# Two-layer trunk: bidirectional HGRN2 and Mamba mixers, each with gated feed-forward

A Trainium2 kernel in Tile, and a series of changes to it. Each change is traced through the code, then its result is given.

The kernel keeps the residual stream in eight SBUF tiles `h` and multiplies by the weights in split precision: each operand of such a product is a `F32R` high part plus a low part, and `mm3` issues three matmuls. Weights are queued in `plan` by `want`, loaded by DMA, split by `halves` into the four-slot tags `whi` and `wlo`, and handed out by `take`, which expects keys in plan order. In each mixer `weave` pulls projection work from a `fill` generator, counts its yielded units, and resumes the per-head or per-group `mix` generators at listed unit times; the PE order is the code order there. PSUM has three `pp` slots, used mostly for projections, and five `pm` slots, used mostly for the rest. Tile derives all semaphores and slot waits from the reads and writes of each tile.

## The inputs

The reference program's inputs, by name, type and shape:

~~~text
x: float32 [1, 512, 1024]
norm1_w: float32 [2, 1024]
norm2_w: float32 [2, 1024]
a_w_in: float32 [1, 1024, 5120]
a_lb_logits: float32 [3, 1024]
a_norm_w: float32 [1, 128]
a_w_out: float32 [1, 1024, 1024]
b_w_in: float32 [1, 1024, 6208]
b_conv_w: float32 [1, 5, 4096]
b_conv_b: float32 [1, 4096]
b_dt_bias: float32 [1, 2, 32]
b_a_log: float32 [1, 2, 32]
b_d_skip: float32 [1, 32]
b_norm_w: float32 [1, 2048]
b_w_out: float32 [1, 2048, 1024]
ffn_w_in: float32 [2, 1024, 5632]
ffn_conv_w: float32 [2, 3, 2816]
ffn_conv_b: float32 [2, 2816]
ffn_w_out: float32 [2, 2816, 1024]
final_norm_w: float32 [1024]
~~~

## The kernel

This version passes the check below.

~~~python
from collections import deque
from contextlib import ExitStack
import concourse.bass as bass
import concourse.tile as tile
from concourse import mybir
from concourse._compat import with_exitstack
from concourse.masks import make_identity
F32 = mybir.dt.float32
F32R = mybir.dt.float32r
I32 = mybir.dt.int32
U8 = mybir.dt.uint8
AF = mybir.ActivationFunctionType
ALU = mybir.AluOpType
PSUM = bass.MemoryType.PSUM
DRAM = bass.MemoryType.DRAM
P = 128
T = 512
NB = T // P
D = 1024
ND = D // P
EPS = 1e-6
HGH = 8
DI = 2048
NG = 8
NH = 32
DFF = 2816
NFF = DFF // P
FHALF = (12, 10)
MAMBA = [(c[0], int(c[1:])) for c in "p0 z0 p1 z1 p2 z2 o2 p3 z3 o2 p4 z4 o2 p5 z5 o2 p6 z6 p7 z7 o8".split()]
STEPS = (35, 44, 45, 50, 53, 57, 61, 66, 71, 74, 77, 80, 88)
LATE = {0: 18}
DTCOL = 64
SZ = 3
ARTANH = (0.11619523831039165, 0.1085165786592581, 0.14296291676788242, 0.19999850679099573, 0.33333333668798704)
def fl(t):
    return t.rearrange("p a b -> p (a b)")
def view(ap, offset, dims):
    return bass.AP(tensor=ap.tensor, offset=ap.offset + offset, ap=[ap.ap[0], *dims])
@with_exitstack
def tile_trunk(ctx: ExitStack, tc: tile.TileContext, x, norm1_w, norm2_w, a_w_in, a_lb_logits, a_norm_w, a_w_out,
               b_w_in, b_conv_w, b_conv_b, b_dt_bias, b_a_log, b_d_skip, b_norm_w, b_w_out,
               ffn_w_in, ffn_conv_w, ffn_conv_b, ffn_w_out, final_norm_w, out):
    nc = tc.nc
    V, A, G, PE = nc.vector, nc.scalar, nc.gpsimd, nc.tensor
    cst = ctx.enter_context(tc.tile_pool(name="cst", bufs=1))
    wp = ctx.enter_context(tc.tile_pool(name="wp", bufs=2))
    ps = ctx.enter_context(tc.tile_pool(name="ps", bufs=3, space=PSUM))
    dram = ctx.enter_context(tc.tile_pool(name="dram", bufs=1, space=DRAM))
    def proj_ps():
        return ps.tile([P, T], F32, tag="pp", name="pp", bufs=3)
    def misc_ps():
        return ps.tile([P, T], F32, tag="pm", name="pm", bufs=5)
    ident = cst.tile([P, P], F32, name="ident")
    make_identity(nc, ident)
    ones = cst.tile([P, P], F32, name="ones")
    V.memset(ones, 1.0)
    nhalf = cst.tile([P, NB], F32, name="nhalf")
    A.activation(nhalf, ones[:, 0:NB], AF.Copy, scale=-0.5)
    h = [cst.tile([P, T], F32, name=f"h{d}") for d in range(ND)]
    uhi = [cst.tile([P, T], F32R, name=f"uhi{d}") for d in range(ND)]
    ulo = [cst.tile([P, T], F32R, name=f"ulo{d}") for d in range(ND)]
    rbc = cst.tile([P, T], F32, name="rbc")
    ssum = cst.tile([P, T], F32, name="ssum")
    rtok = cst.tile([P, NB], F32, name="rtok")
    masks = {}
    colp = cst.tile([P, 4, P], F32, name="colp")
    coln = cst.tile([P, 16], F32, name="coln")
    dtbias = cst.tile([P, 1], F32, name="dtbias")
    nega = cst.tile([P, 1], F32, name="nega")
    lb = cst.tile([P, 8], F32, name="lb")
    olb = cst.tile([P, 8], F32, name="olb")
    W_N1 = (4, 0)
    def col(w, i):
        return (coln if w[0] == 4 else colp[:, w[0], :])[:, w[1] + i:w[1] + i + 1]
    def pv(p):
        return p.rearrange("p (a b) -> p a b", b=P)
    def bmask(m):
        return m.unsqueeze(1).to_broadcast([P, NB, P])
    plan, ready = deque(), deque()
    def want(key, parts, nk):
        for k0 in range(0, nk, 4):
            plan.append((key, [x[k0 * P:min(nk, k0 + 4) * P] for x in parts]))
    def want_out(key, w_out, k0, nk):
        for c in range(4):
            want((key, c), [w_out[k0 * P:(k0 + nk) * P, c * 256:(c + 1) * 256]], nk)
    def load(parts):
        nk = parts[0].shape[0] // P
        raw = wp.tile([P, 4, 256], F32, tag="raw", name="raw", bufs=3)
        c0 = 0
        for src in parts:
            n = src.shape[1]
            nc.sync.dma_start(raw[:, :nk, c0:c0 + n], src.rearrange("(k p) c -> p k c", p=P))
            c0 += n
        return raw, nk, c0
    def halves(raw, nk, c0):
        hi = wp.tile([P, 4, 256], F32R, tag="whi", name="whi", bufs=4)
        lo = wp.tile([P, 4, 256], F32R, tag="wlo", name="wlo", bufs=4)
        r = raw[:, :nk, :c0]
        A.copy(hi[:, :nk, :c0], r)
        V.tensor_tensor(lo[:, :nk, :c0], r, hi[:, :nk, :c0].bitcast(F32), ALU.subtract)
        return hi, lo
    def fetch(n):
        while plan and len(ready) < n:
            k, parts = plan.popleft()
            ready.append((k, halves(*load(parts))))
    def take(key, ahead=2):
        got = []
        while (ready or plan) and (ready[0][0] if ready else plan[0][0]) == key:
            if not ready:
                k, parts = plan.popleft()
                ready.append((k, halves(*load(parts))))
            got.append(ready.popleft()[1])
        assert got, key
        fetch(ahead)
        def part(i, k, c0, n=P):
            return got[k // 4][i][:, k % 4, c0:c0 + n]
        return part
    def mm3(dst, lhi, llo, rhi, rlo, start, stop):
        PE.matmul(dst, lhi, rhi, start=start, stop=False)
        PE.matmul(dst, lhi, rlo, start=False, stop=False)
        PE.matmul(dst, llo, rhi, start=False, stop=stop)
    def proj_ch(p, w, c0):
        yield from proj_chs([(p, w, c0)])
    def proj_chs(ps):
        for k in range(ND):
            for p, w, c0 in ps:
                mm3(p, w(0, k, c0), w(1, k, c0), uhi[k], ulo[k], k == 0, k == ND - 1)
            if k % 2:
                yield 2 * len(ps)
    def proj_tok(p, w, blks):
        for i, b in enumerate(blks):
            bs = slice(b * P, b * P + P)
            for k in range(ND):
                mm3(p[:, i * 256:(i + 1) * 256], uhi[k][:, bs], ulo[k][:, bs], w(0, k, 0, 256), w(1, k, 0, 256),
                    k == 0, k == ND - 1)
                if k % 4 == 3:
                    yield 2
    def weave(fill, jobs, t=0):
        todo = sorted(((t, i) for i, (_, times) in enumerate(jobs) for t in times), reverse=True)
        for c in fill:
            t += c
            while todo and todo[-1][0] <= t:
                next(jobs[todo.pop()[1]][0], None)
        while todo:
            next(jobs[todo.pop()[1]][0], None)
    def even(a, b, n):
        return [a + (b - a) * i / n for i in range(n)]
    def run(g):
        for _ in g:
            pass
    def prep(d, w, tmp):
        split(d, w, h[d])
        squares(d, tmp)
    def split(d, w, src):
        A.activation(uhi[d], src, AF.Copy, scale=col(w, d))
        V.scalar_tensor_tensor(ulo[d], src, col(w, d), uhi[d].bitcast(F32), ALU.mult, ALU.subtract)
    def squares(d, tmp):
        if d == 0:
            A.activation(ssum, h[d], AF.Square)
        else:
            sq = tmp.tile([P, T], F32, tag="pr", name="sq", bufs=2)
            A.activation(sq, h[d], AF.Square)
            V.tensor_tensor(ssum, ssum, sq, ALU.add)
    def stats(tmp, bc=True):
        pst = misc_ps()
        for b in range(NB):
            PE.matmul(pst[:, b:b + 1], ssum[:, b * P:(b + 1) * P], ones[:, 0:1], start=True, stop=True)
        scales(tmp, pst[:, 0:NB], bc)
    def scales(tmp, sums, bc=True):
        ms = tmp.tile([P, NB], F32, tag="ms", name="ms", bufs=2)
        V.tensor_scalar(ms, sums, 1.0 / D, EPS, ALU.mult, ALU.add)
        G.tensor_tensor(rtok, ms, nhalf, ALU.pow)
        if bc:
            dg = tmp.tile([P, T], F32, tag="pr", name="dg", bufs=2)
            for b in range(NB):
                V.tensor_scalar(dg[:, b * P:(b + 1) * P], ident, rtok[:, b:b + 1], None, ALU.mult)
            pb = misc_ps()
            PE.matmul(pb, ones, dg, start=True, stop=True)
            A.copy(rbc, pb)
    def out_proj(key, yhi, ylo, after):
        nk = len(yhi)
        for c in range(4):
            w = take((key, c))
            for i in range(2):
                d = 2 * c + i
                p = proj_ps()
                for k in range(nk):
                    mm3(p, w(0, k, i * P), w(1, k, i * P), yhi[k], ylo[k], k == 0, k == nk - 1)
                    if k % 2:
                        yield 2
                V.tensor_tensor(h[d], h[d], p, ALU.add)
                if after is not None:
                    after(d)
    w_in = a_w_in[0]
    for j in range(HGH // 2):
        for i in range(5):
            want(("a", j, i), [w_in[:, 1024 * i + 256 * j:1024 * i + 256 * (j + 1)]], ND)
    want_out("ao0", a_w_out[0], 0, 6)
    want_out("ao1", a_w_out[0], 6, 2)
    def want_ffn(l):
        w_in, f = ffn_w_in[l], 0
        for n in FHALF:
            for f0 in range(f, f + n, 2):
                want((l, "g", f0), [w_in[:, f0 * P:f0 * P + 256]], ND)
                want((l, "v", f0), [w_in[:, DFF + f0 * P:DFF + f0 * P + 256]], ND)
            want_out((l, f), ffn_w_out[l], f, n)
            f += n
    want_ffn(0)
    w_in = b_w_in[0]
    nout = 0
    for step in MAMBA:
        g = step[1]
        if step[0] == "p":
            want(("bc", g), [w_in[:, 4096 + P * g:4096 + P * (g + 1)], w_in[:, 5120 + P * g:5120 + P * (g + 1)]], ND)
            if g == 0:
                want("dt", [w_in[:, 6144:6208]] * 2, ND)
            want(("x", g), [w_in[:, 2048 + 256 * g:2048 + 256 * (g + 1)]], ND)
        elif step[0] == "z":
            want(("z", g), [w_in[:, 256 * g:256 * (g + 1)]], ND)
        else:
            for n in range(g):
                k, c = min(nout // 4 * 2, 6), nout % 4
                k1 = min(k + 2, 7)
                want((("bo", k), c), [b_w_out[0][2 * k * P:2 * k1 * P, c * 256:(c + 1) * 256]], 2 * (k1 - k))
                nout += 1
    assert nout == 16
    want_out(("bo", 7), b_w_out[0], 14, 2)
    want_ffn(1)
    xp_ctx = ExitStack()
    ip = xp_ctx.enter_context(tc.tile_pool(name="inp", bufs=1, reuse_waits="tile"))
    xt = ip.tile([P, 4, NB, 256], F32, name="xt")
    rows = ip.tile([P, 4, P], F32, name="rows")
    n1 = ip.tile([16, P], F32, name="n1")
    nc.scalar.dma_start(n1, norm1_w.rearrange("l (d p) -> (l d) p", p=P))
    def load_x(c):
        nc.sync.dma_start(xt[:, c], x[0, :, c * 256:(c + 1) * 256].rearrange("(b p) f -> p b f", p=P))
    def rowload(g, r, src):
        n = src.shape[0]
        nc.sync.dma_start(rows[r:r + n, g, :], src)
        return (g, r)
    load_x(0)
    parts = [plan.popleft()[1] for _ in range(4)]
    raws = [None] * 4
    raws[0] = load(parts[0])
    load_x(1)
    raws[2] = load(parts[2])
    load_x(2)
    load_x(3)
    raws[1] = load(parts[1])
    W_LB = rowload(0, 24, a_lb_logits.rearrange("l (d p) -> (l d) p", p=P))
    W_N2 = rowload(0, 0, norm2_w.rearrange("l (d p) -> (l d) p", p=P))
    W_FN = rowload(0, 16, final_norm_w.rearrange("(d p) -> d p", p=P))
    W_AN = rowload(0, 48, a_norm_w)
    W_BN = rowload(0, 49, b_norm_w.rearrange("l (d p) -> (l d) p", p=P))
    W_CB = rowload(0, 65, b_conv_b.rearrange("l (d p) -> (l d) p", p=P))
    cw = b_conv_w[0].rearrange("k (d p) -> (k d) p", p=P)
    rowload(1, 0, cw[0:P])
    rowload(2, 0, cw[P:160])
    fw = ffn_conv_w.rearrange("l k (d p) -> l (k d) p", p=P)
    W_FW = [rowload(2, 32, fw[0]), rowload(3, 0, fw[1])]
    W_FB = rowload(3, 66, ffn_conv_b.rearrange("l (d p) -> (l d) p", p=P))
    for r in (0, 64):
        nc.sync.dma_start(dtbias[r:r + 64], b_dt_bias[0].rearrange("a (b c) -> (a b) c", c=1))
        nc.sync.dma_start(nega[r:r + 64], b_a_log[0].rearrange("a (b c) -> (a b) c", c=1))
    raws[3] = load(parts[3])
    def convcol(tap, i):
        return colp[:, 1 + tap // 4, (tap % 4) * 32 + i:(tap % 4) * 32 + i + 1]
    def first_masks():
        si = ip.tile([P, P], I32, name="si")
        ti = ip.tile([P, P], I32, name="ti")
        G.iota(si, pattern=[[0, P]], base=0, channel_multiplier=1)
        G.iota(ti, pattern=[[1, P]], base=0, channel_multiplier=0)
        xf = ip.tile([P, P], F32, name="xf")
        ge = ip.tile([P, P], F32, name="ge")
        V.tensor_tensor(mU, si, ti, ALU.is_le)
        V.tensor_tensor(si, si, ti, ALU.bitwise_xor)
        V.tensor_copy(xf, si)
        masks[0] = cst.tile([P, P], U8, name="m0")
        V.tensor_scalar(masks[0], xf, 0.0, None, ALU.is_equal)
        for m in (2, 4, 8, 16, 32):
            masks[m] = cst.tile([P, P], U8, name=f"m{m}")
            V.tensor_scalar(ge, xf, float(m), None, ALU.is_ge)
            V.scalar_tensor_tensor(masks[m], xf, float(2 * m), ge, ALU.is_lt, ALU.mult)
    def params():
        for g, n in enumerate((97, 128, 98, 110)):
            pt = misc_ps()
            PE.transpose(pt[:, :n], rows[:n, g, :], ident[:n, :n])
            V.tensor_copy(colp[:, g, :n], pt[:, :n])
        l0, l1, l2 = (colp[:, 0, W_LB[1] + 8 * i:W_LB[1] + 8 * i + 8] for i in range(3))
        lmx = ip.tile([P, 8], F32, name="lmx")
        lex = ip.tile([P, 3, 8], F32, name="lex")
        lsm = ip.tile([P, 8], F32, name="lsm")
        V.tensor_tensor(lmx, l0, l1, ALU.max)
        V.tensor_tensor(lmx, lmx, l2, ALU.max)
        for i, l in enumerate((l0, l1, l2)):
            V.tensor_tensor(lex[:, i, :], l, lmx, ALU.subtract)
        yield
        A.activation(fl(lex), fl(lex), AF.Exp)
        A.activation(nega, nega, AF.Exp)
        V.tensor_scalar(nega, nega, -1.0, None, ALU.mult)
        V.tensor_tensor(lsm, lex[:, 0, :], lex[:, 1, :], ALU.add)
        V.tensor_tensor(lsm, lsm, lex[:, 2, :], ALU.add)
        V.reciprocal(lsm, lsm)
        V.tensor_tensor(lb, lex[:, 0, :], lsm, ALU.mult)
        V.tensor_scalar(olb, lb, -1.0, 1.0, ALU.mult, ALU.add)
    px = {}
    def come(*ds):
        for d in ds:
            px[d] = misc_ps()
            for b in range(NB):
                PE.transpose(px[d][:, b * P:(b + 1) * P], xt[:, d // 2, b, (d % 2) * P:(d % 2 + 1) * P], ident)
    def stay(*ds):
        for d in ds:
            V.tensor_copy(h[d], px[d])
    first = [proj_ps(), proj_ps(), proj_ps(), misc_ps()]
    def first_products(t, k0, nk, w):
        for k in range(k0, k0 + nk):
            for i in range(2):
                ws = slice(i * P, (i + 1) * P)
                mm3(first[2 * t + i], w[0][:, k % 4, ws], w[1][:, k % 4, ws], uhi[k], ulo[k], k == 0, k == ND - 1)
    mU = cst.tile([P, P], U8, name="mU")
    with tc.manual_schedule(engines={mybir.EngineType.PE, mybir.EngineType.DVE, mybir.EngineType.Activation}):
        pt = misc_ps()
        for _ in range(16):
            PE.transpose(pt[:, P:2 * P], ident, ident)
        first_masks()
        PE.transpose(pt[:, :16], n1, ident[:16, :16])
        V.tensor_copy(coln, pt[:, :16])
        come(0, 1, 2, 3)
        split(0, W_N1, px[0])
        split(1, W_N1, px[1])
        w = halves(*raws[0])
        first_products(0, 0, 2, w)
        stay(0, 1)
        come(4, 5)
        split(2, W_N1, px[2])
        split(3, W_N1, px[3])
        first_products(0, 2, 2, w)
        stay(2, 3)
        come(6, 7)
        w = halves(*raws[2])
        split(4, W_N1, px[4])
        split(5, W_N1, px[5])
        first_products(1, 0, 4, w)
        stay(4, 5)
        w = halves(*raws[1])
        split(6, W_N1, px[6])
        split(7, W_N1, px[7])
        first_products(0, 4, 4, w)
        stay(6, 7)
        w = halves(*raws[3])
        fetch(2)
        sq = ip.tile([P, 4, 256], F32, name="sq")
        sqs = ip.tile([P, NB], F32, name="sqs")
        for b in range(NB):
            A.activation(sq, xt[:, :, b, :], AF.Square, accum_out=sqs[:, b:b + 1])
        lower = params()
        next(lower)
        first_products(1, 4, 2, w)
        scales(ip, sqs)
        run(lower)
        first_products(1, 6, 2, w)
        fetch(4)
    xp_ctx.close()
    def hgrn2():
        st = ExitStack()
        pool = st.enter_context(tc.tile_pool(name="hg", bufs=1, reuse_waits="tile"))
        yhi = [pool.tile([P, T], F32R, name=f"yhi{i}") for i in range(HGH)]
        ylo = [pool.tile([P, T], F32R, name=f"ylo{i}") for i in range(HGH)]
        def t2k(tag, bufs, name=None):
            return pool.tile([P, T], F32, tag=tag, name=name or tag, bufs=bufs)
        heads = {}
        def proj_pair(j):
            q, F = [], []
            if j > 0:
                wq = take(("a", j, 0))
            for i in range(2):
                if j == 0:
                    p = first[i]
                else:
                    p = proj_ps()
                    yield from proj_ch(p, wq, i * P)
                t = t2k("pr", 2)
                V.tensor_tensor(t, p, rbc, ALU.mult)
                s = t2k("sg_", 1)
                A.activation(s, t, AF.Sigmoid)
                q.append(t2k("q", 3))
                V.tensor_tensor(q[i], t, s, ALU.mult)
                F.append(pool.tile([P, 2, T], F32, tag="F", name="F", bufs=2))
            def gate(i, dr, w, p=None):
                if p is None:
                    p = proj_ps()
                    yield from proj_ch(p, w, i * P)
                t = t2k("pr", 2)
                V.tensor_tensor(t, p, rbc, ALU.mult)
                A.activation(t, t, AF.Sigmoid)
                hd = 2 * j + i
                V.tensor_scalar(F[i][:, dr, :], t, olb[:, hd:hd + 1], lb[:, hd:hd + 1], ALU.mult, ALU.add)
            wf = take(("a", j, 1)) if j > 0 else None
            for i in range(2):
                yield from gate(i, 0, wf, first[2 + i] if j == 0 else None)
            wb = take(("a", j, 2))
            for i in range(2):
                yield from gate(i, 1, wb)
            g = []
            v = pool.tile([P, NB, 256], F32, tag="v", name="v", bufs=2)
            for i in range(2):
                heads[2 * j + i] = (q[i], F[i], v, g)
            wv = take(("a", j, 3))
            for c in range(2):
                p = proj_ps()
                yield from proj_tok(p, wv, (2 * c, 2 * c + 1))
                for b in range(2):
                    A.activation(v[:, 2 * c + b, :], p[:, b * 256:(b + 1) * 256], AF.Copy,
                                 scale=rtok[:, 2 * c + b:2 * c + b + 1])
            wg = take(("a", j, 4))
            for i in range(2):
                p = proj_ps()
                yield from proj_ch(p, wg, i * P)
                t = t2k("pr", 2)
                V.tensor_tensor(t, p, rbc, ALU.mult)
                s = t2k("sg_", 1)
                A.activation(s, t, AF.Sigmoid)
                g.append(t2k("g", 3))
                V.tensor_tensor(g[i], t, s, ALU.mult)
        def mix(hd):
            q, F, v, g = heads[hd]
            i = hd % 2
            KF, QB, QF, KB = range(4)
            kq = pool.tile([P, 4, T], F32, tag="kq", name="kq", bufs=2)
            A.activation(kq[:, KF, :], F[:, 0, :], AF.Copy, scale=-1.0, bias=1.0)
            A.activation(kq[:, KB, :], F[:, 1, :], AF.Copy, scale=-1.0, bias=1.0)
            V.tensor_tensor(kq[:, QF, :], q, F[:, 0, :], ALU.mult)
            V.tensor_tensor(kq[:, QB, :], q, F[:, 1, :], ALU.mult)
            at0 = t2k("at0", 2)
            diag = pv(at0)
            ks = t2k("km", 2)
            V.tensor_tensor(ks, kq[:, KF, :], kq[:, KB, :], ALU.add)
            p0 = misc_ps()
            for b in range(NB):
                bs = slice(b * P, b * P + P)
                PE.matmul(p0[:, bs], ks[:, bs], q[:, bs], start=True, stop=True)
            yield
            tot = F
            m = 1
            while m < P:
                n2 = T // (2 * m)
                if m < 64:
                    km = t2k("km", 2)
                    A.copy(km.rearrange("p (a b c) -> p a b c", b=2, c=m),
                           view(kq, 0, [[2 * m, n2], [3 * T + m, 2], [1, m]]))
                    pl = misc_ps()
                    for b in range(NB):
                        bs = slice(b * P, b * P + P)
                        qm = view(kq, T + b * P, [[2 * m, P // (2 * m)], [T + m, 2], [1, m]])
                        PE.matmul(pl[:, bs], km[:, bs], qm, start=True, stop=True)
                    if m == 1:
                        A.copy(diag, pv(pl))
                        V.copy_predicated(diag, bmask(masks[0]), pv(p0))
                    else:
                        V.copy_predicated(diag, bmask(masks[m]), pv(pl))
                else:
                    pl = misc_ps()
                    for b in range(NB):
                        PE.matmul(pl[0:64, b * P + 64:b * P + 128], kq[:, KF, b * P:b * P + 64],
                                  kq[:, QF, b * P + 64:b * P + 128], start=True, stop=True)
                        PE.matmul(pl[64:128, b * P:b * P + 64], kq[:, KB, b * P + 64:b * P + 128],
                                  kq[:, QB, b * P:b * P + 64], start=True, stop=True)
                    A.copy(pv(at0[0:64])[:, :, 64:128], pv(pl[0:64])[:, :, 64:128])
                    A.copy(pv(at0[64:128])[:, :, 0:64], pv(pl[64:128])[:, :, 0:64])
                w = T // m
                def tv(half):
                    return view(tot, half, [[w, 2], [2, n2], [0, m]])
                qk2 = view(kq, QF * T + m, [[T, 2], [2 * m, n2], [1, m]])
                kq1 = view(kq, 0, [[T, 2], [2 * m, n2], [1, m]])
                V.tensor_tensor(qk2, qk2, tv(0), ALU.mult)
                V.tensor_tensor(kq1, kq1, tv(1), ALU.mult)
                nt = pool.tile([P, 2, n2], F32, tag=f"tot{m}", name=f"tot{m}", bufs=2 if m > 2 else 1)
                V.tensor_tensor(nt, view(tot, 0, [[w, 2], [2, n2]]), view(tot, 1, [[w, 2], [2, n2]]), ALU.mult)
                tot = nt
                m *= 2
                yield
            kt, blocks = [], ((0, 1, 2), (3, 2, 1))
            for a, bl in zip((KF, KB), blocks):
                pl = misc_ps()
                for n, b in enumerate(bl):
                    PE.transpose(pl[:, n * P:(n + 1) * P], kq[:, a, b * P:(b + 1) * P], ident)
                kt.append(pool.tile([P, 3 * P], F32, tag="kt", name="kt", bufs=2))
                A.copy(kt[-1], pl[:, 0:3 * P])
            yield
            states = {}
            for dr, bl in enumerate(blocks):
                pl = misc_ps()
                for n, b in enumerate(bl):
                    PE.matmul(pl[:, n * P:(n + 1) * P], kt[dr][:, n * P:(n + 1) * P], v[:, b, i * P:(i + 1) * P],
                              start=True, stop=True)
                sd = pool.tile([P, 3, P], F32, tag="sd", name="sd", bufs=2)
                A.copy(sd[:, 0, :], pl[:, 0:P])
                for n in (1, 2):
                    V.scalar_tensor_tensor(sd[:, n, :], sd[:, n - 1, :], tot[:, dr, bl[n]:bl[n] + 1],
                                           pl[:, n * P:(n + 1) * P], ALU.mult, ALU.add)
                for n, b in enumerate(bl):
                    states[dr, b + 1 - 2 * dr] = sd[:, n, :]
            yield
            yield
            po = misc_ps()
            for t in range(NB):
                ts = slice(t * P, (t + 1) * P)
                parts = [(at0[:, ts], v[:, t, i * P:(i + 1) * P])]
                parts += [(kq[:, a, ts], states[dr, t]) for dr, a in ((0, QF), (1, QB)) if (dr, t) in states]
                for n, (l, r) in enumerate(parts):
                    PE.matmul(po[:, ts], l, r, start=n == 0, stop=n == len(parts) - 1)
            on = t2k("on", 1)
            ss = pool.tile([P, NB], F32, tag="ss", name="ss", bufs=2)
            for t in range(NB):
                A.activation(on[:, t * P:(t + 1) * P], po[:, t * P:(t + 1) * P], AF.Square, accum_out=ss[:, t:t + 1])
            V.tensor_scalar(ss, ss, 1.0 / P, EPS, ALU.mult, ALU.add)
            rs = pool.tile([P, NB], F32, tag="rs", name="rs", bufs=2)
            G.tensor_tensor(rs, ss, nhalf, ALU.pow)
            for t in range(NB):
                A.activation(on[:, t * P:(t + 1) * P], po[:, t * P:(t + 1) * P], AF.Copy, scale=rs[:, t:t + 1])
            yield
            pt = misc_ps()
            for t in range(NB):
                PE.transpose(pt[:, t * P:(t + 1) * P], on[:, t * P:(t + 1) * P], ident)
            y = t2k("y", 1)
            V.scalar_tensor_tensor(y, pt, col(W_AN, 0), g[i], ALU.mult, ALU.mult)
            A.copy(yhi[hd], y)
            V.tensor_tensor(ylo[hd], y, yhi[hd].bitcast(F32), ALU.subtract)
            yield
        def fill():
            for j in range(HGH // 2):
                yield from proj_pair(j)
            yield from out_proj("ao0", yhi[:6], ylo[:6], None)
        jobs = [(mix(i), even(*w, 13)) for i, w in enumerate((
            (50, 128), (90, 170), (132, 208), (170, 248), (215, 287), (248, 312), (291, 350), (314, 368)))]
        with tc.manual_schedule(engines={mybir.EngineType.PE}):
            weave(fill(), jobs, 32)
        run(out_proj("ao1", yhi[6:], ylo[6:], lambda d: prep(d, (W_N2[0], W_N2[1]), pool)))
        stats(pool)
        st.close()
    def ffn(l, after, fin):
        st = ExitStack()
        pool = st.enter_context(tc.tile_pool(name="ffn", bufs=1, reuse_waits="tile"))
        gp = [pool.tile([P, T + 2], F32, name=f"gp{i}") for i in range(2)]
        for g in gp:
            V.memset(g[:, 0:1], 0.0)
            V.memset(g[:, T + 1:T + 2], 0.0)
        def gate(f, p):
            g = gp[f % 2]
            V.tensor_tensor(g[:, 1:T + 1], p, rbc, ALU.mult)
            c = pool.tile([P, T], F32, tag="c", name="c", bufs=2)
            A.activation(c, g[:, 0:T], AF.Identity, scale=col(W_FW[l], f), bias=col(W_FB, l * NFF + f))
            for k in (1, 2):
                V.scalar_tensor_tensor(c, g[:, k:k + T], col(W_FW[l], k * NFF + f), c, ALU.mult, ALU.add)
            s = pool.tile([P, T], F32, tag="s", name="s", bufs=3)
            A.activation(s, c, AF.Silu)
            V.tensor_tensor(s, s, rbc, ALU.mult)
            return s
        def val(s, p):
            V.tensor_tensor(s, s, p, ALU.mult)
            yh = pool.tile([P, T], F32R, tag="yh", name="yh", bufs=13)
            yl = pool.tile([P, T], F32R, tag="yl", name="yl", bufs=13)
            A.copy(yh, s)
            V.tensor_tensor(yl, s, yh.bitcast(F32), ALU.subtract)
            return yh, yl
        def proj(w, i):
            p = proj_ps()
            run(proj_ch(p, w, i * P))
            return p
        f = 0
        for n, aft in zip(FHALF, (None, lambda d: after(d, pool))):
            ys = []
            f0 = f
            while f < f0 + n:
                wg = take((l, "g", f))
                if f == 0:
                    wv = take((l, "v", f))
                    pg, pv = [proj_ps(), proj_ps()], [misc_ps(), misc_ps()]
                    run(proj_chs([(p, w, i * P) for pair, w in ((pg, wg), (pv, wv)) for i, p in enumerate(pair)]))
                    gs = [gate(f + i, pg[i]) for i in range(2)]
                else:
                    gs = [gate(f + i, proj(wg, i)) for i in range(2)]
                    wv = take((l, "v", f))
                    pv = [None, None]
                for i in range(2):
                    ys.append(val(gs[i], proj(wv, i) if pv[i] is None else pv[i]))
                f += 2
            run(out_proj((l, f0), [y[0] for y in ys], [y[1] for y in ys], aft))
        fin(pool)
        st.close()
    def mamba():
        st = ExitStack()
        pool = st.enter_context(tc.tile_pool(name="mb", bufs=1, reuse_waits="tile"))
        NR = 2 * NH
        H = T // 2
        def t2k(tag, bufs):
            return pool.tile([P, T], F32, tag=tag, name=tag, bufs=bufs)
        col_t = pool.tile([P, NB, NR], F32, name="col_t")
        ec_t = pool.tile([P, NB, NR], F32, name="ec_t")
        dec_t = pool.tile([P, NB, NR], F32, name="dec_t")
        dt_t = pool.tile([P, NB, NR], F32, name="dt_t")
        al_b = pool.tile([P, NR, NB], F32, name="al_b")
        dsk = pool.tile([P, NH], F32, name="dsk")
        ac_d = dram.tile([NR, T], F32, name="ac_d")
        al_d = dram.tile([NR, NB], F32, name="al_d")
        nc.gpsimd.dma_start(dsk, b_d_skip.to_broadcast([P, NH]))
        xp = [pool.tile([P, T + 4], F32, name=f"xp{i}") for i in range(2)]
        for t in xp:
            V.memset(t[:, 0:2], 0.0)
            V.memset(t[:, T + 2:T + 4], 0.0)
        def conv(p, i, ch, tag, bufs):
            t = xp[i % 2]
            V.tensor_tensor(t[:, 2:T + 2], p, rbc, ALU.mult)
            c = t2k(tag, bufs)
            A.activation(c, t[:, 0:T], AF.Identity, scale=convcol(0, ch), bias=col(W_CB, ch))
            for k in range(1, 5):
                V.scalar_tensor_tensor(c, t[:, k:k + T], convcol(k, ch), c, ALU.mult, ALU.add)
            A.activation(c, c, AF.Silu)
            return c
        def r128(tag, bufs=2):
            return t2k(tag, bufs)[:, 0:H]
        def steps(x1):
            bias, na = dtbias, nega
            e, s, s2, acc = r128("sz", SZ), r128("th", 1), r128("pr"), r128("E1")
            V.tensor_scalar(x1, x1, bias, None, ALU.add)
            A.activation(e, x1, AF.Abs)
            A.activation(e, e, AF.Exp, scale=-1.0)
            V.tensor_scalar(s, e, 2.0, None, ALU.add)
            V.reciprocal(s, s)
            V.tensor_tensor(s, s, e, ALU.mult)
            V.tensor_tensor(s2, s, s, ALU.mult)
            V.tensor_scalar(acc, s2, ARTANH[0], None, ALU.mult)
            for k in ARTANH[1:]:
                V.scalar_tensor_tensor(acc, acc, k, s2, ALU.add, ALU.mult)
            V.scalar_tensor_tensor(s, acc, 1.0, s, ALU.add, ALU.mult)
            V.tensor_scalar(x1, x1, 0.0, None, ALU.max)
            dt = r128("E0")
            V.scalar_tensor_tensor(dt, s, 2.0, x1, ALU.mult, ALU.add)
            la, cu = r128("R", 4), r128("R", 4)
            V.tensor_scalar(la, dt, na, None, ALU.mult)
            V.tensor_scalar(e, dt, 1e-38, None, ALU.max)
            A.activation(e, e, AF.Ln)
            al = pool.tile([P, 2], F32, name="al")
            for r0 in range(0, P, NR):
                fw, bw = slice(r0, r0 + NH), slice(r0 + NH, r0 + NR)
                for b in range(2):
                    bs = slice(b * P, (b + 1) * P)
                    V.tensor_tensor_scan(cu[fw, bs], ones[fw], la[fw, bs], 0.0, ALU.mult, ALU.add)
                    rev = [[-1, P]]
                    V.tensor_tensor_scan(view(cu[bw], b * P + P - 1, rev), ones[bw], view(la[bw], b * P + P - 1, rev),
                                         0.0, ALU.mult, ALU.add)
                V.tensor_copy(al[fw], view(cu[fw], P - 1, [[P, 2]]))
                V.tensor_copy(al[bw], view(cu[bw], 0, [[P, 2]]))
            for i in range(2):
                nc.sync.dma_start(ac_d[:, i * H:(i + 1) * H], cu[i * NR:(i + 1) * NR])
                nc.sync.dma_start(al_d[:, 2 * i:2 * i + 2], al[i * NR:(i + 1) * NR])
            nc.sync.dma_start(al_b, al_d.rearrange("(o a) b -> o a b", o=1).to_broadcast([P, NR, NB]))
            V.tensor_tensor(e, e, cu, ALU.subtract)
            yield
            for src, dst, fn in ((cu, ec_t, AF.Exp), (e, col_t, AF.Copy), (dt, dt_t, AF.Copy)):
                pt = misc_ps()
                for b in range(2):
                    PE.transpose(pt[:, b * P:(b + 1) * P], src[:, b * P:(b + 1) * P], ident)
                A.activation(dst.rearrange("p (i b) r -> p b i r", b=2),
                             pt[:, 0:T // 2].rearrange("p (b i r) -> p b i r", b=2, r=NR), fn)
            V.tensor_tensor(dec_t, col_t, al_b.rearrange("p r b -> p b r"), ALU.add)
            A.activation(fl(dec_t), fl(dec_t), AF.Exp)
            A.activation(fl(al_b), fl(al_b), AF.Exp)
        groups = {}
        def proj_group(g):
            wbc = take(("bc", g))
            r = []
            pd = None
            for i, (tag, bufs, ch) in enumerate((("sb", 1, 16 + g), ("sc", 2, 24 + g))):
                p = proj_ps()
                if g == 0 and i == 0:
                    pd = proj_ps()
                    wd = take("dt")
                    yield from proj_chs([(p, wbc, 0), (pd, wd, 0)])
                else:
                    yield from proj_ch(p, wbc, i * P)
                r.append(conv(p, i, ch, tag, bufs))
                if pd is not None and i == 0:
                    x1 = r128("cb", 1)
                    for n in range(2):
                        rs = slice(n * NR, (n + 1) * NR)
                        hs = slice(n * H, (n + 1) * H)
                        V.tensor_tensor(x1[rs], pd[rs, hs], rbc[rs, hs], ALU.mult)
            wx = take(("x", g))
            for i in range(2):
                p = proj_ps()
                yield from proj_ch(p, wx, i * P)
                r.append(conv(p, i, 2 * g + i, "sx", 2))
                if g == 0 and i == 0:
                    step0 = steps(x1)
                    next(step0)
                    groups["steps"] = step0
            z = []
            groups[g] = (*r, z)
        def proj_z(g):
            z = groups[g][4]
            wz = take(("z", g))
            for c in range(2):
                p = proj_ps()
                yield from proj_tok(p, wz, (2 * c, 2 * c + 1))
                z.append(t2k("sz", SZ))
                for b in range(2):
                    bs = slice(b * 256, (b + 1) * 256)
                    A.activation(z[c][:, bs], p[:, bs], AF.Silu, scale=rtok[:, 2 * c + b:2 * c + b + 1])
        def h4(ap):
            return ap.rearrange("p n (h e) -> p n h e", e=64)
        def mix(g):
            sb, sc, sx0, sx1, z = groups[g]
            hs = 4 * g
            b_t = pool.tile([P, NB, P], F32, tag="bt", name="bt", bufs=1)
            pt = misc_ps()
            for b in range(NB):
                PE.transpose(pt[:, b * P:(b + 1) * P], sb[:, b * P:(b + 1) * P], ident)
            A.copy(fl(b_t), pt)
            pcb = misc_ps()
            for b in range(NB):
                bs = slice(b * P, (b + 1) * P)
                PE.matmul(pcb[:, bs], sb[:, bs], sc[:, bs], start=True, stop=True)
            cb = t2k("cb", 1)
            A.copy(cb, pcb)
            yield
            x_t = pool.tile([P, NB, 256], F32, tag="xt", name="xt", bufs=1)
            for c in range(2):
                pt = misc_ps()
                for b in range(2):
                    for i, sx in enumerate((sx0, sx1)):
                        o = b * 256 + i * P
                        tb = 2 * c + b
                        PE.transpose(pt[:, o:o + P], sx[:, tb * P:(tb + 1) * P], ident)
                A.copy(fl(x_t[:, 2 * c:2 * c + 2, :]), pt)
            yield
            def hv(t, c0, n, dr):
                return t[:, c0:c0 + n, dr * NH + hs:dr * NH + hs + 4].unsqueeze(3).to_broadcast([P, n, 4, 64])
            def weights(j):
                hd = hs + j
                e2 = []
                for dr in range(2):
                    r = t2k("R", 4)
                    nc.sync.dma_start(r, ac_d[dr * NH + hd:dr * NH + hd + 1, :].to_broadcast([P, T]))
                    e = t2k(f"E{dr}", 2)
                    for b in range(NB):
                        bs = slice(b * P, (b + 1) * P)
                        A.activation(e[:, bs], r[:, bs], AF.Identity, bias=col_t[:, b, dr * NH + hd:dr * NH + hd + 1])
                    e2.append(e)
                V.copy_predicated(pv(e2[1]), bmask(mU), pv(e2[0]))
                A.activation(e2[1], e2[1], AF.Exp)
                V.tensor_tensor(e2[0], e2[1], cb, ALU.mult)
                return e2[0]
            ws = []
            xds = []
            for dr in range(2):
                xd = pool.tile([P, 3, 256], F32, tag="xd", name="xd", bufs=2)
                V.tensor_tensor(h4(xd), h4(x_t[:, dr:dr + 3, :]), hv(dec_t, dr, 3, dr), ALU.mult)
                xds.append(xd)
            hin = []
            for dr in range(2):
                yield
                hi = pool.tile([P, 3, 256], F32, tag=f"hin{dr}", name="hin", bufs=1)
                pa, pb = misc_ps(), misc_ps()
                order = (0, 1, 2) if dr == 0 else (2, 1, 0)
                dsts = (pa[:, 0:256], pa[:, 256:512], pb[:, 0:256])
                for dst, c in zip(dsts, order):
                    PE.matmul(dst, b_t[:, dr + c, :], xds[dr][:, c, :], start=True, stop=True)
                for n, c in enumerate(order):
                    dst = dsts[n]
                    if n == 0:
                        A.copy(hi[:, c, :], dst)
                    else:
                        prev = order[n - 1]
                        r0 = dr * NH + hs
                        e = al_b[:, r0:r0 + 4, dr + c].unsqueeze(2).to_broadcast([P, 4, 64])
                        V.tensor_tensor(hi[:, c, :].rearrange("p (h e) -> p h e", e=64),
                                        hi[:, prev, :].rearrange("p (h e) -> p h e", e=64), e, ALU.mult)
                        V.tensor_tensor(hi[:, c, :], hi[:, c, :], dst, ALU.add)
                hin.append(hi)
                ws.append(weights(dr))
            cd = pool.tile([P, NB], F32, tag="cd", name="cd", bufs=2)
            th = t2k("th", 1)
            for b in range(NB):
                bs = slice(b * P, (b + 1) * P)
                V.scalar_tensor_tensor(th[:, bs], cb[:, bs], 1.0, ident, ALU.mult, ALU.mult, accum_out=cd[:, b:b + 1])
            dx = pool.tile([P, NB, 4], F32, tag="dx", name="dx", bufs=2)
            V.tensor_tensor(dx, dt_t[:, :, NH + hs:NH + hs + 4], cd.unsqueeze(2).to_broadcast([P, NB, 4]), ALU.mult)
            V.tensor_tensor(dx, dx, dsk[:, hs:hs + 4].unsqueeze(1).to_broadcast([P, NB, 4]), ALU.add)
            y = pool.tile([P, NB, 256], F32, tag="y", name="y", bufs=1)
            V.tensor_tensor(h4(y), h4(x_t), dx.unsqueeze(3).to_broadcast([P, NB, 4, 64]), ALU.mult)
            py = [misc_ps(), misc_ps()]
            for j in range(4):
                yield
                w = ws[j]
                for b in range(NB):
                    o = (b % 2) * 256 + j * 64
                    PE.matmul(py[b // 2][:, o:o + 64], w[:, b * P:(b + 1) * P], x_t[:, b, j * 64:(j + 1) * 64],
                              start=True, stop=True)
                dr, c0 = j // 2, 2 * (j % 2)
                cs = [c for c in range(c0, c0 + 2) if (c > 0 if dr == 0 else c < NB - 1)]
                po = misc_ps()
                for i, c in enumerate(cs):
                    PE.matmul(po[:, i * 256:(i + 1) * 256], sc[:, c * P:(c + 1) * P],
                              hin[dr][:, c - 1 if dr == 0 else c, :], start=True, stop=True)
                k = len(cs)
                t = t2k("pr", 2)
                tv = t.rearrange("p (n f) -> p n f", f=256)[:, 0:k, :]
                V.tensor_tensor(h4(tv), h4(po.rearrange("p (n f) -> p n f", f=256)[:, 0:k, :]),
                                hv(ec_t, cs[0], k, dr), ALU.mult)
                V.tensor_tensor(y[:, cs[0]:cs[0] + k, :], y[:, cs[0]:cs[0] + k, :], tv, ALU.add)
                if j < 2:
                    ws.append(weights(j + 2))
            ss = pool.tile([P, NB], F32, tag="ss", name="ss", bufs=2)
            for c in range(2):
                yv = fl(y[:, 2 * c:2 * c + 2, :])
                V.tensor_tensor(yv, yv, py[c], ALU.add)
                V.tensor_tensor(yv, yv, z[c], ALU.mult)
                for b in range(2):
                    bs = slice(b * 256, (b + 1) * 256)
                    A.activation(z[c][:, bs], yv[:, bs], AF.Square, accum_out=ss[:, 2 * c + b:2 * c + b + 1])
            V.tensor_scalar(ss, ss, 1.0 / 256, EPS, ALU.mult, ALU.add)
            rs = pool.tile([P, NB], F32, tag="rs", name="rs", bufs=2)
            G.tensor_tensor(rs, ss, nhalf, ALU.pow)
            for b in range(NB):
                A.activation(y[:, b, :], y[:, b, :], AF.Copy, scale=rs[:, b:b + 1])
            yield
            yield
            yield
            yield
            yhi, ylo = [], []
            for i in range(2):
                yhi.append(pool.tile([P, T], F32R, tag="yh", name="yh", bufs=6))
                ylo.append(pool.tile([P, T], F32R, tag="yl", name="yl", bufs=6))
                pt = misc_ps()
                for b in range(NB):
                    PE.transpose(pt[:, b * P:(b + 1) * P], y[:, b, i * P:(i + 1) * P], ident)
                n = col(W_BN, 2 * g + i)
                A.activation(yhi[i], pt, AF.Copy, scale=n)
                V.scalar_tensor_tensor(ylo[i], pt, n, yhi[i].bitcast(F32), ALU.mult, ALU.subtract)
            ys[g] = (yhi, ylo)
            yield
        ys = {}
        def out_part(g0, g1, after):
            return out_proj(("bo", g0), [y for g in range(g0, g1) for y in ys[g][0]],
                            [y for g in range(g0, g1) for y in ys[g][1]], after)
        def outs():
            for k in (0, 2, 4):
                yield from out_part(k, k + 2, None)
            yield from out_part(6, 7, None)
        out_work = outs()
        def fill():
            done = 0
            for kind, g in MAMBA:
                if kind == "p":
                    yield from proj_group(g)
                elif kind == "z":
                    yield from proj_z(g)
                else:
                    done += g
                    while out_at[0] < out_units(done):
                        c = next(out_work)
                        out_at[0] += c
                        yield c
            yield from out_work
        def out_units(n):
            return 8 * min(n, 12) + 4 * max(n - 12, 0)
        out_at = [0]
        def step_columns():
            run(groups["steps"])
            yield
        jobs, t, nout = [(step_columns(), [DTCOL])], 0, 0
        for kind, g in MAMBA:
            if kind == "p":
                if g == 0:
                    t += 8
                jobs.append((mix(g), [t + LATE.get(g, 0) + o for o in STEPS]))
                t += 32
            elif kind == "z":
                t += 16
            else:
                t += out_units(nout + g) - out_units(nout)
                nout += g
        with tc.manual_schedule(engines={mybir.EngineType.PE}):
            weave(fill(), jobs)
        run(out_part(7, 8, lambda d: prep(d, (W_N2[0], W_N2[1] + 8), pool)))
        stats(pool)
        st.close()
    ot = []
    def out_tile(d, pool):
        squares(d, pool)
        A.activation(h[d], h[d], AF.Copy, scale=col(W_FN, d))
        if d == 0:
            ot.extend(misc_ps() for _ in range(NB))
        if d < 4:
            for b in range(NB):
                PE.transpose(ot[b][:, d * P:(d + 1) * P], h[d][:, b * P:(b + 1) * P], ident)
    def final(pool):
        stats(pool, bc=False)
        ot.extend(proj_ps() for _ in range(3))
        ot.append(misc_ps())
        for b in range(NB):
            for d in range(4, ND):
                PE.transpose(ot[4 + b][:, (d - 4) * P:(d - 3) * P], h[d][:, b * P:(b + 1) * P], ident)
        for i, p in enumerate(ot):
            o = pool.tile([P, T], F32, tag="o", name="o", bufs=8)
            b = i % NB
            if i % 2:
                A.activation(o, p, AF.Copy, scale=rtok[:, b:b + 1])
            else:
                V.tensor_scalar(o, p, rtok[:, b:b + 1], None, ALU.mult)
            nc.sync.dma_start(out[0, b * P:(b + 1) * P, i // NB * T:(i // NB + 1) * T], o)
    hgrn2()
    ffn(0, lambda d, pool: prep(d, (W_N1[0], W_N1[1] + 8), pool), stats)
    mamba()
    ffn(1, out_tile, final)
_INS = ['x', 'norm1_w', 'norm2_w', 'a_w_in', 'a_lb_logits', 'a_norm_w', 'a_w_out', 'b_w_in', 'b_conv_w', 'b_conv_b',
        'b_dt_bias', 'b_a_log', 'b_d_skip', 'b_norm_w', 'b_w_out', 'ffn_w_in', 'ffn_conv_w', 'ffn_conv_b',
        'ffn_w_out', 'final_norm_w']
_OUTS = [((1, 512, 1024), 'float32')]
def kernel(**inputs):
    import numpy as _np
    import concourse.bacc as _bacc
    import concourse.tile as _tile
    from concourse import mybir as _mybir
    from concourse.bass_utils import run_bass_kernel_spmd as _run
    nc = _bacc.Bacc("TRN2", target_bir_lowering=False, num_devices=1)
    arrays, args = {}, []
    for name in _INS:
        a = _np.ascontiguousarray(inputs[name])
        arrays[f"in_{name}_dram"] = a
        args.append(nc.dram_tensor(f"in_{name}_dram", a.shape, _mybir.dt.from_np(a.dtype), kind="ExternalInput").ap())
    for i, (shape, dtype) in enumerate(_OUTS):
        dt = _mybir.dt.from_np(_np.dtype(dtype))
        args.append(nc.dram_tensor(f"out_{i}_dram", shape, dt, kind="ExternalOutput").ap())
    with _tile.TileContext(nc) as tc:
        tile_trunk(tc, *args)
    r = _run(nc, [arrays], core_ids=[0])
    got = tuple(r.results[0][f"out_{i}_dram"] for i in range(len(_OUTS)))
    return got[0]
~~~

## The check

Each version is built for the chip and then run in the instruction-level simulator with its race detector on. The run must end, and the outputs must be finite and agree with the reference within bounds. A version can fail by a data race (a PSUM bank conflict among them), a semaphore race, a deadlock, NaN or inf, wrong values, a read of memory that it has not written, or a refusal by the build. The simulator fills memory that was never written with NaN and refuses most reads of bytes that still belong to an earlier tile. Tile gives a tile its slot at its first write; tiles of one tag take their slots in the order in which the code first writes them, while other ready work may be reordered; a deadlock over slots is found when the kernel is built.

## Change 1, to the kernel above

~~~diff
--- before.py
+++ after.py
@@ -432,8 +432,13 @@
             A.activation(kq[:, KB, :], F[:, 1, :], AF.Copy, scale=-1.0, bias=1.0)
             V.tensor_tensor(kq[:, QF, :], q, F[:, 0, :], ALU.mult)
             V.tensor_tensor(kq[:, QB, :], q, F[:, 1, :], ALU.mult)
-            at0 = t2k("at0", 2)
+            at0, at1 = t2k("at0", 2), t2k("at1", 1)
+            at2 = pool.tile([P, NB, 256], F32, tag="at2", name="at2", bufs=1)
             diag = pv(at0)
+            def at(s, t):
+                if s // 2 != t // 2:
+                    return at2[:, s, (t % 2) * P:(t % 2 + 1) * P]
+                return (at0 if s == t else at1)[:, s * P:(s + 1) * P]
             ks = t2k("km", 2)
             V.tensor_tensor(ks, kq[:, KF, :], kq[:, KB, :], ALU.add)
             p0 = misc_ps()
@@ -480,36 +485,32 @@
                 tot = nt
                 m *= 2
                 yield
-            kt, blocks = [], ((0, 1, 2), (3, 2, 1))
-            for a, bl in zip((KF, KB), blocks):
+            pl = misc_ps()
+            for s in range(NB):
+                t = s ^ 1
+                a, c = (KF, QF) if s < t else (KB, QB)
+                PE.matmul(pl[:, s * P:(s + 1) * P], kq[:, a, s * P:(s + 1) * P], kq[:, c, t * P:(t + 1) * P],
+                          start=True, stop=True)
+            A.copy(at1, pl)
+            yield
+            for off, tb in ((QF * T + 3 * P, 2), (0, 1)):
+                e = view(kq, off, [[T, 2], [1, P]])
+                V.tensor_tensor(e, e, view(tot, tb, [[NB, 2], [0, P]]), ALU.mult)
+            for half in range(2):
                 pl = misc_ps()
-                for n, b in enumerate(bl):
-                    PE.transpose(pl[:, n * P:(n + 1) * P], kq[:, a, b * P:(b + 1) * P], ident)
-                kt.append(pool.tile([P, 3 * P], F32, tag="kt", name="kt", bufs=2))
-                A.copy(kt[-1], pl[:, 0:3 * P])
-            yield
-            states = {}
-            for dr, bl in enumerate(blocks):
-                pl = misc_ps()
-                for n, b in enumerate(bl):
-                    PE.matmul(pl[:, n * P:(n + 1) * P], kt[dr][:, n * P:(n + 1) * P], v[:, b, i * P:(i + 1) * P],
+                a, c = ((KF, QF), (KB, QB))[half]
+                o = 256 * (1 - half)
+                for b in range(2):
+                    s = 2 * half + b
+                    PE.matmul(pl[:, b * 256:(b + 1) * 256], kq[:, a, s * P:(s + 1) * P], kq[:, c, o:o + 256],
                               start=True, stop=True)
-                sd = pool.tile([P, 3, P], F32, tag="sd", name="sd", bufs=2)
-                A.copy(sd[:, 0, :], pl[:, 0:P])
-                for n in (1, 2):
-                    V.scalar_tensor_tensor(sd[:, n, :], sd[:, n - 1, :], tot[:, dr, bl[n]:bl[n] + 1],
-                                           pl[:, n * P:(n + 1) * P], ALU.mult, ALU.add)
-                for n, b in enumerate(bl):
-                    states[dr, b + 1 - 2 * dr] = sd[:, n, :]
-            yield
-            yield
+                A.copy(fl(at2[:, 2 * half:2 * half + 2, :]), pl)
+                yield
             po = misc_ps()
             for t in range(NB):
-                ts = slice(t * P, (t + 1) * P)
-                parts = [(at0[:, ts], v[:, t, i * P:(i + 1) * P])]
-                parts += [(kq[:, a, ts], states[dr, t]) for dr, a in ((0, QF), (1, QB)) if (dr, t) in states]
-                for n, (l, r) in enumerate(parts):
-                    PE.matmul(po[:, ts], l, r, start=n == 0, stop=n == len(parts) - 1)
+                for s in range(NB):
+                    PE.matmul(po[:, t * P:(t + 1) * P], at(s, t), v[:, s, i * P:(i + 1) * P],
+                              start=s == 0, stop=s == NB - 1)
             on = t2k("on", 1)
             ss = pool.tile([P, NB], F32, tag="ss", name="ss", bufs=2)
             for t in range(NB):
~~~

The change replaces the chained block states in the HGRN2 `mix` with direct attention tiles `at1` and `at2` for every pair of token blocks. Two things are to be checked: whether the in-place scaling of `kq` by `tot` gives each block pair exactly the decay of the blocks between them, and whether single-buffered `at1` and `at2` are released by one head before PE order needs them for the next.

After the level loop `tot` is `[P, 2, 4]`, one product per direction and block. Plane `KF` then carries decay to its block's end and `QF` decay from its block's start; `KB` and `QB` mirror them. The `at1` matmuls pair `s` with `s ^ 1`, neighbours with no block between, and read `kq` before the scaling, which Tile holds behind them. The scaling multiplies block 3 of `QF` and `KB` by block 2's totals, and block 0 of `KF` and `QB` by block 1's. So (0,2) gets block 1, (1,2) nothing, (1,3) block 2 and (0,3) both; the four backward pairs get the same blocks.

The body still has 13 yields for `even(*w, 13)`. Counting resumes from 0, `at1` is written in resume 8, `at2` in 9 and 10, and both are read in 11. Head 0 reads at 116 and head 1 writes `at1` at 139.2; the tightest pair, heads 6 and 7, has 340.9 against 347.2. Every reader precedes the next writer in PE order, so no wait points forward. The new tiles take 2 + 4 KiB, what `kt` and `sd` took.

Verdict: it passes the check.

Result: the version passed the check.

## Change 2, on top of change 1

~~~diff
--- before.py
+++ after.py
@@ -26,11 +26,6 @@
 DFF = 2816
 NFF = DFF // P
 FHALF = (12, 10)
-MAMBA = [(c[0], int(c[1:])) for c in "p0 z0 p1 z1 p2 z2 o2 p3 z3 o2 p4 z4 o2 p5 z5 o2 p6 z6 p7 z7 o8".split()]
-STEPS = (35, 44, 45, 50, 53, 57, 61, 66, 71, 74, 77, 80, 88)
-LATE = {0: 18}
-DTCOL = 64
-SZ = 3
 ARTANH = (0.11619523831039165, 0.1085165786592581, 0.14296291676788242, 0.19999850679099573, 0.33333333668798704)
 def fl(t):
     return t.rearrange("p a b -> p (a b)")
@@ -207,23 +202,18 @@
             f += n
     want_ffn(0)
     w_in = b_w_in[0]
-    nout = 0
-    for step in MAMBA:
-        g = step[1]
-        if step[0] == "p":
-            want(("bc", g), [w_in[:, 4096 + P * g:4096 + P * (g + 1)], w_in[:, 5120 + P * g:5120 + P * (g + 1)]], ND)
-            if g == 0:
-                want("dt", [w_in[:, 6144:6208]] * 2, ND)
-            want(("x", g), [w_in[:, 2048 + 256 * g:2048 + 256 * (g + 1)]], ND)
-        elif step[0] == "z":
-            want(("z", g), [w_in[:, 256 * g:256 * (g + 1)]], ND)
-        else:
-            for n in range(g):
-                k, c = min(nout // 4 * 2, 6), nout % 4
-                k1 = min(k + 2, 7)
-                want((("bo", k), c), [b_w_out[0][2 * k * P:2 * k1 * P, c * 256:(c + 1) * 256]], 2 * (k1 - k))
-                nout += 1
-    assert nout == 16
+    for g in range(NG):
+        want(("bc", g), [w_in[:, 4096 + P * g:4096 + P * (g + 1)], w_in[:, 5120 + P * g:5120 + P * (g + 1)]], ND)
+        if g == 0:
+            want("dt", [w_in[:, 6144:6208]] * 2, ND)
+        want(("x", g), [w_in[:, 2048 + 256 * g:2048 + 256 * (g + 1)]], ND)
+        want(("z", g), [w_in[:, 256 * g:256 * (g + 1)]], ND)
+        if 2 <= g < 6:
+            for c in ((0, 1), (2, 3))[g % 2]:
+                k = g - 2 - g % 2
+                want((("bo", k), c), [b_w_out[0][2 * k * P:(2 * k + 4) * P, c * 256:(c + 1) * 256]], 4)
+    want_out(("bo", 4), b_w_out[0], 8, 4)
+    want_out(("bo", 6), b_w_out[0], 12, 2)
     want_out(("bo", 7), b_w_out[0], 14, 2)
     want_ffn(1)
     xp_ctx = ExitStack()
@@ -623,7 +613,7 @@
             return t2k(tag, bufs)[:, 0:H]
         def steps(x1):
             bias, na = dtbias, nega
-            e, s, s2, acc = r128("sz", SZ), r128("th", 1), r128("pr"), r128("E1")
+            e, s, s2, acc = r128("sz"), r128("th", 1), r128("pr"), r128("E1")
             V.tensor_scalar(x1, x1, bias, None, ALU.add)
             A.activation(e, x1, AF.Abs)
             A.activation(e, e, AF.Exp, scale=-1.0)
@@ -699,13 +689,11 @@
                     groups["steps"] = step0
             z = []
             groups[g] = (*r, z)
-        def proj_z(g):
-            z = groups[g][4]
             wz = take(("z", g))
             for c in range(2):
                 p = proj_ps()
                 yield from proj_tok(p, wz, (2 * c, 2 * c + 1))
-                z.append(t2k("sz", SZ))
+                z.append(t2k("sz", 2))
                 for b in range(2):
                     bs = slice(b * 256, (b + 1) * 256)
                     A.activation(z[c][:, bs], p[:, bs], AF.Silu, scale=rtok[:, 2 * c + b:2 * c + b + 1])
@@ -846,43 +834,28 @@
         def out_part(g0, g1, after):
             return out_proj(("bo", g0), [y for g in range(g0, g1) for y in ys[g][0]],
                             [y for g in range(g0, g1) for y in ys[g][1]], after)
-        def outs():
-            for k in (0, 2, 4):
-                yield from out_part(k, k + 2, None)
+        def fill():
+            for g in range(NG):
+                yield from proj_group(g)
+                if 2 <= g < 6:
+                    if g % 2 == 0:
+                        part = out_part(g - 2, g, None)
+                    for c in part:
+                        yield c
+                        left[g] -= c
+                        if left[g] <= 0:
+                            break
+            yield from out_part(4, 6, None)
             yield from out_part(6, 7, None)
-        out_work = outs()
-        def fill():
-            done = 0
-            for kind, g in MAMBA:
-                if kind == "p":
-                    yield from proj_group(g)
-                elif kind == "z":
-                    yield from proj_z(g)
-                else:
-                    done += g
-                    while out_at[0] < out_units(done):
-                        c = next(out_work)
-                        out_at[0] += c
-                        yield c
-            yield from out_work
-        def out_units(n):
-            return 8 * min(n, 12) + 4 * max(n - 12, 0)
-        out_at = [0]
+        left = {2: 16, 3: 99, 4: 16, 5: 99}
         def step_columns():
             run(groups["steps"])
             yield
-        jobs, t, nout = [(step_columns(), [DTCOL])], 0, 0
-        for kind, g in MAMBA:
-            if kind == "p":
-                if g == 0:
-                    t += 8
-                jobs.append((mix(g), [t + LATE.get(g, 0) + o for o in STEPS]))
-                t += 32
-            elif kind == "z":
-                t += 16
-            else:
-                t += out_units(nout + g) - out_units(nout)
-                nout += g
+        jobs, t = [(step_columns(), [64])], 8
+        for g in range(NG):
+            late = 18 if g == 0 else 0
+            jobs.append((mix(g), [t + late + o for o in (35, 44, 45, 50, 53, 57, 61, 66, 71, 74, 77, 80, 88)]))
+            t += 64 if 2 <= g < 6 else 48
         with tc.manual_schedule(engines={mybir.EngineType.PE}):
             weave(fill(), jobs)
         run(out_part(7, 8, lambda d: prep(d, (W_N2[0], W_N2[1] + 8), pool)))
~~~

The change replaces the `MAMBA` step list with fixed loops, folds `proj_z` into `proj_group`, and gives tag `sz` two buffers throughout. Two things are to be checked: whether the order of `want` calls matches the order of `take` calls as `fill` suspends and resumes `out_part`, and whether the `sz` slots held by `e` and `z` are released without waiting on PE work queued behind their next writers.

Each group's `want` calls run `bc`, `dt` for group 0, `x`, `z`, and `proj_group` takes them in that order. In `out_part(0, 2, None)` four `k` tiles make each `c` yield 8 units. `left[2]` is 16, so the loop breaks on the yield that ends `c` = 1, before the next `take`. `part` keeps the generator alive; group 3 resumes it after its `z` and takes 2 and 3, as planned by `((0, 1), (2, 3))[g % 2]`. Groups 4 and 5 do the same with `k` = 2, then keys 4, 6 and 7 follow in both lists.

`e` holds one `sz` slot until the transposes in `step_columns` at 64, and group 0's first `z` tile holds the other. The second is written after unit 56. PE work from 56 to 64 is group 1's `bc` and the start of `mix(0)`, which need neither tile; one of three `pp` slots stays held, and `e` is freed. Group 1's first `z` tile follows unit 96, while `mix(0)` reads its `z` at 8 + 18 + 71 = 97, reached at 98 with two `pp` slots held. Later readers at `t` + 71 precede writers at `t` + 88 or more.

Verdict: it passes the check.

Result: the version passed the check.

## Change 3, to the kernel above

~~~diff
--- before.py
+++ after.py
@@ -870,18 +870,11 @@
         def step_columns():
             run(groups["steps"])
             yield
-        jobs, t, nout = [(step_columns(), [DTCOL])], 0, 0
-        for kind, g in MAMBA:
-            if kind == "p":
-                if g == 0:
-                    t += 8
-                jobs.append((mix(g), [t + LATE.get(g, 0) + o for o in STEPS]))
-                t += 32
-            elif kind == "z":
-                t += 16
-            else:
-                t += out_units(nout + g) - out_units(nout)
-                nout += g
+        jobs, t = [(step_columns(), [64])], 8
+        for g in range(NG):
+            late = 18 if g == 0 else 0
+            jobs.append((mix(g), [t + late + o for o in (35, 44, 45, 50, 53, 57, 61, 66, 71, 74, 77, 80, 88)]))
+            t += 64 if 2 <= g < 6 else 48
         with tc.manual_schedule(engines={mybir.EngineType.PE}):
             weave(fill(), jobs)
         run(out_part(7, 8, lambda d: prep(d, (W_N2[0], W_N2[1] + 8), pool)))
~~~

The change computes the Mamba job times from a fixed loop over groups with literal offsets instead of walking `MAMBA`, `STEPS`, `LATE` and `DTCOL`. Two things are to be checked: whether each `mix` job's times fall after `fill` has issued the projections that it reads, and whether the advance of `t` per group equals the units that `fill` yields for that group.

In group 0 the `bc` and `dt` projections together yield 16 units, the second `bc` 8 and the two `x` parts 16, so `groups[0]` is set after unit 40. `mix(0)` unpacks it at 8 + 18 + 35 = 61. `groups["steps"]` is set after unit 32 and `step_columns` runs at 64. For later groups `t` is the start of `bc`, `groups[g]` follows `t` + 32, and the first resume is at `t` + 35. The `z` tiles are complete after `t` + 48 and are read in the ninth resume, at `t` + 71. `ys[1]` appears at 56 + 88 = 144, and `out_part(0, 2, None)` starts at 152.

A group yields 32 units from `bc` and `x` and 16 from `z`, which is 48; the extra 8 of `dt` are the initial `t` of 8. Groups 2 to 5 are followed by an `o2`, where `out_units` rises by 16, making 64. The loop's bases are therefore 8, 56, 104, 168, 232, 296, 360 and 408; from 56 on they are the positions at which `fill` begins each group. The literal offsets repeat `STEPS`, `LATE` and `DTCOL`, so every job time is that of the passing kernel. `o8` comes after the last job's base and shifts none of them.

Verdict: it passes the check.

Result: the version passed the check.

## Change 4, on top of change 2

~~~diff
--- before.py
+++ after.py
@@ -205,7 +205,7 @@
     for g in range(NG):
         want(("bc", g), [w_in[:, 4096 + P * g:4096 + P * (g + 1)], w_in[:, 5120 + P * g:5120 + P * (g + 1)]], ND)
         if g == 0:
-            want("dt", [w_in[:, 6144:6208]] * 2, ND)
+            want("dt", [w_in[:, 6144:6208]], ND)
         want(("x", g), [w_in[:, 2048 + 256 * g:2048 + 256 * (g + 1)]], ND)
         want(("z", g), [w_in[:, 256 * g:256 * (g + 1)]], ND)
         if 2 <= g < 6:
~~~

The change loads the 64 `dt` weight columns once instead of twice side by side. Two things are to be checked: whether every column of `whi` and `wlo` that `proj_chs` reads for `wd` has been written by `halves` for that tile, and whether partitions 64 to 127 of `pd` hold the `dt` projection that `x1` takes for the second half of the tokens.

`load` adds up the widths of its parts, so the single `w_in[:, 6144:6208]` gives `c0` = 64, and `halves` writes only `hi[:, :nk, :c0]` and `lo[:, :nk, :c0]`: columns 0 to 63 of each `k` row. `proj_group(0)` then runs `proj_chs([(p, wbc, 0), (pd, wd, 0)])`, which calls `w(0, k, c0)`. `part` has the default `n=P`, so the stationary operand is columns 0 to 127. Columns 64 to 127 were never written for this tile. Tag `whi` has four slots, which the HGRN2 and feed-forward weights have already been through, so those bytes still belong to an earlier `whi` tile. The first `pd` matmul, at `k` = 0, reads `whi` and is refused.

The second place is a fault too. The Trainium skill's TensorE page gives a matmul as `lhsT.T @ rhs`, so output partition 64 + j comes from weight column 64 + j. `x1[rs]` for `n` = 1 takes partitions 64 to 127 of `pd` as the second half's `dt`, and they hold products with old weights. That read comes after the matmul, so the simulator meets the stale `whi` bytes first; a chip would compute wrong steps.

Verdict: it reads memory that it has not written, or goes out of bounds.

Result: the version read memory that it had not written, or went out of bounds.

~~~text
RuntimeError: Attempt to read data for sbuf tensor whi_6004 (id: 814) accessed memory that's potentially conflicting with
  - whi_5793 (line 91, id: 788)
~~~
